# Two-layer trunk mixing mLSTM, gated linear attention, retention and squared-ReLU FFN

A Trainium2 kernel in Tile, and a series of changes to it. Each change is traced through the code, then its result is given.

The kernel runs two layers over 1024 tokens in two halves of 512, mostly keeping features on the 128 partitions. Projections are three-pass F32R matmuls on `hi` and `lo` parts held in `up` and `wp`, and the vector, scalar and GpSimd engines evacuate, normalise and square the results. Each call of `mixer` handles 256 tokens: gated linear attention builds its scores over seven block levels in `Pg`, and the three mixers carry their states in `Cst`, `Sg` and `Sr`. The residual stream lives in the DRAM tiles `hD`, first filled by `x_residual`. Ordering comes from tracked reads and writes of tiles, from slot release within each tag, and from a few explicit edges made by `after` and `behind`.

## The inputs

The reference program's inputs, by name, type and shape:

~~~text
x: float32 [1, 1024, 1024]
positions: int32 [1, 1024]
norm_pre_mix: float32 [2, 1024]
norm_post_mix: float32 [2, 1024]
norm_pre_ffn: float32 [2, 1024]
norm_post_ffn: float32 [2, 1024]
w_in: float32 [2, 1024, 3096]
mlstm_conv_w: float32 [2, 4, 512]
mlstm_i_bias: float32 [2, 4]
mlstm_f_bias: float32 [2, 4]
mlstm_norm: float32 [2, 512]
gla_w_up: float32 [2, 16, 128]
gla_gate_bias: float32 [2, 128]
gla_norm: float32 [2, 256]
ret_norm: float32 [2, 256]
w_out: float32 [2, 1024, 1024]
w_ff1: float32 [2, 1024, 4096]
w_ff2: float32 [2, 4096, 1024]
~~~

## The kernel

This version passes the check below. Parts that the changes do not touch are left out, as marked.

~~~python
import math
from contextlib import ExitStack
import numpy as np
import concourse.bass as bass
import concourse.tile as tile
from concourse import mybir
from concourse._compat import with_exitstack
F32 = mybir.dt.float32
F32R = mybir.dt.float32r
I32 = mybir.dt.int32
U8 = mybir.dt.uint8
AF = mybir.ActivationFunctionType
ALU = mybir.AluOpType
PSUM = bass.MemoryType.PSUM
DRAM = bass.MemoryType.DRAM
P = 128
D = 1024
T = 1024
DEPTH = 2
KT = D // P
NH = 2
TH = T // NH
NC = TH // P
QT = 256
EPS = 1e-6
DFF = 4 * D
LEVELS = (64, 32, 16, 8, 4, 2, 1)
VW = 516
BIG = 1e30
WPRIO = 6000
XPRIO = 8000
EPRIO = 9000
NPRIO = 2500
PROWS = 114
@with_exitstack
def hybrid_trunk(ctx, tc, a, out):
    nc = tc.nc
    V, S, G, PE = nc.vector, nc.scalar, nc.gpsimd, nc.tensor
    cp = ctx.enter_context(tc.tile_pool(name="cp", bufs=1))
    wp = ctx.enter_context(tc.tile_pool(name="wp", bufs=3))
    up = ctx.enter_context(tc.tile_pool(name="up", bufs=16))
    accp = ctx.enter_context(tc.tile_pool(name="accp", bufs=8))
    tp = ctx.enter_context(tc.tile_pool(name="tp", bufs=4))
    np_ = ctx.enter_context(tc.tile_pool(name="np_", bufs=2))
    m1 = ctx.enter_context(tc.tile_pool(name="m1", bufs=1))
    m2 = ctx.enter_context(tc.tile_pool(name="m2", bufs=2))
    dr = ctx.enter_context(tc.tile_pool(name="dr", bufs=1, space=DRAM))
    pd = ctx.enter_context(tc.tile_pool(name="pd", bufs=2, space=PSUM))
    psc = ctx.enter_context(tc.tile_pool(name="psc", bufs=2, space=PSUM))
    pac = ctx.enter_context(tc.tile_pool(name="pac", bufs=3, space=PSUM))
    ptr = ctx.enter_context(tc.tile_pool(name="ptr", bufs=1, space=PSUM))
    dma = nc.sync.dma_start
    def after(later, earlier):
        tc.add_manual_dep(later.ins, earlier.ins.name,
                          mybir.DependencyInfo(mybir.DependencyClass.Sync, mybir.DependencyReason.DATA), reason="order")
    def behind(later, earlier):
        tc.add_manual_dep(later.ins, earlier.ins.name,
                          mybir.DependencyInfo(mybir.DependencyClass.NoSync, mybir.DependencyReason.DATA), reason="order")
    def const(name, shape, dt=F32):
        t = cp.tile(shape, dt, tag=name, name=name)
        dma(out=t, in_=a[name])
        return t
    table0 = S.preload_act_table_set("natural_log_exp_and_others")
    ca = const("c_a", [P, 139])
    ident, fcol, hsel, gout = ca[:, 0:128], ca[:, 128:130], ca[:, 130:134], ca[:, 134:139]
    ones = cp.tile([P, P], F32, tag="ones", name="ones")
    G.memset(ones, 1.0)
    zeros = cp.tile([P, 1], F32, tag="zeros", name="zeros")
    G.memset(zeros, 0.0)
    epsc = cp.tile([P, 1], F32, tag="epsc", name="epsc")
    G.memset(epsc, EPS)
    onec = cp.tile([P, 1], F32, tag="onec", name="onec")
    G.memset(onec, 1.0)
    hD = [dr.tile([KT, P, TH], F32, tag=f"hD{h}", name=f"hD{h}") for h in range(NH)]
    pre_row = m1.tile([16, P], F32, tag="ge", name="pre_row", bufs=2)
    dma(out=pre_row, in_=a["norm_pre_mix"].rearrange("l (k p) -> (l k) p", p=P))
    prm = cp.tile([P, PROWS], F32, tag="prm", name="prm")
    pps = ptr.tile([P, 512], F32, tag="tr", name="pps0")
    PE.transpose(pps[:, 0:16], pre_row, ident[:16, :16])
    V.tensor_copy(out=prm[:, 0:16], in_=pps[:, 0:16])
    def load_params():
        prow = m1.tile([P, P], F32, tag="ge", name="prow", bufs=2)
        G.memset(prow, 0.0)
        for nm, r, n in (("norm_post_mix", 16, 16), ("norm_pre_ffn", 32, 16), ("norm_post_ffn", 48, 16),
                         ("mlstm_norm", 64, 8), ("gla_norm", 72, 4), ("ret_norm", 76, 4)):
            dma(out=prow[r:r + n, :], in_=a[nm].rearrange("l (k p) -> (l k) p", p=P))
        dma(out=prow[80:112, :], in_=a["mlstm_conv_w"].rearrange("l t (k p) -> (l t k) p", p=P))
        dma(out=prow[112:114, :], in_=a["gla_gate_bias"])
        pps = ptr.tile([P, 512], F32, tag="tr", name="pps1")
        PE.transpose(pps[:, 0:P], prow, ident)
        V.tensor_copy(out=prm[:, 16:PROWS], in_=pps[:, 16:PROWS])
# ... lines 92 to 101 left out
    ibs = cp.tile([4, DEPTH], F32, tag="ibs", name="ibs")
    fbs = cp.tile([4, DEPTH], F32, tag="fbs", name="fbs")
    ib = [ibs[:, l:l + 1] for l in range(DEPTH)]
    fb = [fbs[:, l:l + 1] for l in range(DEPTH)]
    def load_small():
        with nc.allow_non_contiguous_dma(reason="16 biases"):
            dma(out=ibs, in_=a["mlstm_i_bias"].rearrange("l h -> h l"))
            dma(out=fbs, in_=a["mlstm_f_bias"].rearrange("l h -> h l"))
    cosD = dr.tile([P, T], F32, tag="cosD", name="cosD")
    sinD = dr.tile([P, T], F32, tag="sinD", name="sinD")
    def rotary(hold):
        TWO_PI = 2.0 * math.pi
        C1 = 6.28125
        C2 = float(np.float32(TWO_PI - C1))
        C2 = float(np.frombuffer((np.frombuffer(np.float32(C2).tobytes(), np.uint32) & 0xFFFFF000).astype(np.uint32).tobytes(), np.float32)[0])
        C3 = float(np.float32(TWO_PI - C1 - C2))
        MAGIC = 12582912.0
        PI_LO = float(np.nextafter(np.float32(math.pi), np.float32(0)))
        halfpi = cp.tile([P, 1], F32, tag="halfpi", name="halfpi")
        G.memset(halfpi, math.pi / 2)
        posi = a["positions"]
        for s0 in range(0, T, 512):
            pi = accp.tile([P, 512], I32, tag="acc", name=f"pi{s0}")
            dma(out=pi, in_=posi[0:1, s0:s0 + 512].to_broadcast([P, 512]))
            ang = accp.tile([P, 512], F32, tag="acc", name=f"ang{s0}")
            conv = V.tensor_copy(out=ang, in_=pi)
            if hold is not None:
                after(conv, hold)
            V.tensor_scalar(out=ang, in0=ang, scalar1=fcol[:, 0:1], scalar2=None, op0=ALU.mult)
            kk = accp.tile([P, 512], F32, tag="acc", name=f"kk{s0}")
            V.tensor_scalar(out=kk, in0=ang, scalar1=1.0 / TWO_PI, scalar2=MAGIC, op0=ALU.mult, op1=ALU.add)
            V.tensor_scalar(out=kk, in0=kk, scalar1=-MAGIC, scalar2=None, op0=ALU.add)
            for cst in (C1, C2, C3):
                V.scalar_tensor_tensor(out=ang, in0=kk, scalar=-cst, in1=ang, op0=ALU.mult, op1=ALU.add)
            V.tensor_scalar(out=ang, in0=ang, scalar1=PI_LO, scalar2=-PI_LO, op0=ALU.min, op1=ALU.max)
            sn = accp.tile([P, 512], F32, tag="acc", name=f"sn{s0}")
            S.activation(out=sn, in_=ang, func=AF.Sin)
            V.tensor_scalar(out=sn, in0=sn, scalar1=fcol[:, 1:2], scalar2=None, op0=ALU.mult)
            dma(out=sinD[:, s0:s0 + 512], in_=sn)
            S.activation(out=ang, in_=ang, func=AF.Abs)
            cs = accp.tile([P, 512], F32, tag="acc", name=f"cs{s0}")
            last_sin = S.activation(out=cs, in_=ang, func=AF.Sin, scale=-1.0, bias=halfpi)
            dma(out=cosD[:, s0:s0 + 512], in_=cs)
        table = S.preload_act_table_set("natural_log_exp_and_others")
        after(table, last_sin)
    cb = cp.tile([P, 768], F32, tag="c_b", name="c_b")
    lmask, dm, gin = cb[:, 0:128], cb[:, 128:640], cb[:, 640:768]
    lvm = cp.tile([P, len(LEVELS) * 64], U8, tag="lvm", name="lvm")
    def load_masks():
        dma(out=cb, in_=a["c_b"])
        lvf = m1.tile([P, len(LEVELS) * 64], F32, tag="mqk", name="lvf")
        dma(out=lvf, in_=a["c_lvm"])
        V.tensor_copy(out=lvm, in_=lvf)
    def zeroed(name, shape):
        t = cp.tile(shape, F32, tag=name, name=name)
        G.memset(t, 0.0)
        return t
# ... lines 159 to 165 left out
    def wslot(src, n, name):
        with tc.high_priority(offset=WPRIO):
            raw = wp.tile([P, 4, 272], F32, tag="raw", name=f"r_{name}")
            dma(out=raw[:, :, :n], in_=src.rearrange("(k p) c -> p k c", p=P))
            hi = wp.tile([P, 4, 272], F32R, tag="whi", name=f"h_{name}")
            lo = wp.tile([P, 4, 272], F32R, tag="wlo", name=f"l_{name}")
# ... lines 172 to 174 left out
    def mm3(ps, ah, al, bh, bl, start, stop):
        PE.matmul(ps, al, bh, start=start, stop=False)
        PE.matmul(ps, ah, bl, start=False, stop=False)
        PE.matmul(ps, ah, bh, start=False, stop=stop)
    def split(src, name):
        hi = up.tile([P, TH], F32R, tag="uh", name=f"uh_{name}")
        lo = up.tile([P, TH], F32R, tag="ul", name=f"ul_{name}")
# ... lines 182 to 184 left out
    def fm_group(w, u, evac, name):
        nk = w.shape[0] // 512
        sl = [wslot(w[512 * k:512 * (k + 1), :], 256, f"{name}_{k}") for k in range(nk)]
        ps = [pd.tile([P, 512], F32, tag="d", name=f"d_{name}_{m}") for m in range(2)]
        for k in range(nk):
            for m in range(2):
                for j in range(4):
                    uh, ul = u[4 * k + j]
                    mm3(ps[m], sl[k][0][:, j, m * P:(m + 1) * P], sl[k][1][:, j, m * P:(m + 1) * P],
                        uh, ul, k == 0 and j == 0, k == nk - 1 and j == 3)
                if k == nk - 1:
                    with tc.high_priority(offset=EPRIO):
                        evac(m, ps[m])
    def tm_group(w, u, evac, name):
        n = w.shape[1]
        sl = [wslot(w[512 * k:512 * (k + 1), :], n, f"{name}_{k}") for k in range(2)]
        for c in range(NC):
            ps = pd.tile([P, 512], F32, tag="d", name=f"d_{name}_{c}")
# ... lines 203 to 209 left out
    def sumsq_add(ss, sq, first, eng=V):
        if first:
            return sq
        eng.tensor_tensor(out=ss, in0=ss, in1=sq, op=ALU.add)
        return ss
    def newton(r, v):
        V.tensor_tensor(out=v, in0=v, in1=r, op=ALU.mult)
        V.tensor_tensor(out=v, in0=v, in1=r, op=ALU.mult)
        V.tensor_scalar(out=v, in0=v, scalar1=-0.5, scalar2=1.5, op0=ALU.mult, op1=ALU.add)
        V.tensor_tensor(out=r, in0=r, in1=v, op=ALU.mult)
    def rstd_of(ss, name):
        ps = psc.tile([P, 512], F32, tag="sc", name=f"nps_{name}")
        PE.matmul(ps, ones, ss, start=True, stop=True)
        v = np_.tile([P, TH], F32, tag="nt", name=f"nv_{name}", bufs=3)
# ... lines 224 to 229 left out
    def square_sum(tiles, name):
        ss = None
        for kt in range(KT):
            if kt == 0:
                ss = np_.tile([P, TH], F32, tag="ss", name=f"ss_{name}", bufs=3)
                S.activation(out=ss, in_=tiles[0], func=AF.Square)
            else:
                sq = np_.tile([P, TH], F32, tag="nt", name=f"sq_{name}_{kt}", bufs=3)
# ... lines 238 to 240 left out
    def pre_norm(h, l, key, name):
        r = rstd_of(square_sum(h, name), name)
        u = []
        for kt in range(KT):
            w = np_.tile([P, TH], F32, tag="nt", name=f"w_{name}_{kt}", bufs=3)
# ... lines 246 to 248 left out
    def post_norm(half, acc, ss, l, key, name, store):
        r = rstd_of(ss, name)
        for kt in range(KT):
            hl = tp.tile([P, TH], F32, tag="hl", name=f"hl_{name}_{kt}", bufs=2)
# ... lines 253 to 258 left out
    class Proj:
        def __init__(self, l, half):
            n = f"{l}{half}"
            self.l, self.half, self.n = l, half, n
            self.fm = dr.tile([8, P, TH], F32, tag=f"pf{n}", name=f"pf{n}")
            self.v = dr.tile([TH, D], F32, tag=f"pv{n}", name=f"pv{n}")
            self.gate = dr.tile([8, P, TH], F32, tag=f"pg{n}", name=f"pg{n}")
            self.y = dr.tile([8, P, TH], F32, tag=f"py{n}", name=f"py{n}")
            self.gi = dr.tile([2, 2, 4, QT], F32, tag=f"gi{n}", name=f"gi{n}")
            self.gst = m2.tile([P, NC, 80], F32, tag="gst", name=f"gst{n}")
            G.memset(self.gst, 0.0)
    def gate_evac(pj, t0, silu):
        def f(m, ps):
            t = t0 + m
            nm = f"g{pj.n}_{t}"
            x = tp.tile([P, TH], F32, tag="tmp", name=f"gx_{nm}")
            S.copy(out=x, in_=ps)
            z = tp.tile([P, TH], F32, tag="tmp", name=f"gz_{nm}")
# ... lines 277 to 288 left out
    def in_groups(pj, u):
        l = pj.l
        w = a["w_in"][l]
        def fm(c0, t0):
            def ev(m, ps):
                x = tp.tile([P, TH], F32, tag="tmp", name=f"px{pj.n}_{t0 + m}")
                S.copy(out=x, in_=ps)
                dma(out=pj.fm[t0 + m], in_=x)
            return lambda: fm_group(w[:, c0:c0 + 256], u, ev, f"in{pj.n}_{c0}")
        def tm(c0, c1, v0, extra=()):
            def ev(c, ps):
                x = tp.tile([P, 256], F32, tag="tmp", name=f"pv{pj.n}_{c0}_{c}")
                S.copy(out=x, in_=ps[:, :256])
                dma(out=pj.v[c * P:(c + 1) * P, v0:v0 + 256], in_=x)
                for d0, s0, n in extra:
                    V.tensor_copy(out=pj.gst[:, c, d0:d0 + n], in_=ps[:, s0:s0 + n])
            return lambda: tm_group(w[:, c0:c1], u, ev, f"in{pj.n}_{c0}")
        def gate(c0, t0, silu):
            return lambda: fm_group(w[:, c0:c0 + 256], u, gate_evac(pj, t0, silu), f"in{pj.n}_{c0}")
# ... lines 308 to 316 left out
    def neg_softplus(x, e, name):
        S.activation(out=e, in_=x, func=AF.Abs)
        S.activation(out=e, in_=e, func=AF.Exp, scale=-1.0)
        S.activation(out=e, in_=e, func=AF.Ln, bias=onec[:x.shape[0]])
        V.scalar_tensor_tensor(out=x, in0=x, scalar=0.0, in1=e, op0=ALU.min, op1=ALU.subtract)
    def mixer(pj, prev, q):
# ... lines 323 to 331 left out
        ps = ptr.tile([P, 512], F32, tag="tr", name=f"rt{nm}")
        for c in range(2):
            PE.transpose(ps[:80, c * P:(c + 1) * P], pj.gst[:, c0 + c, :], ident)
        st = m1.tile([36, QT], F32, tag="st", name=f"st{nm}")
# ... lines 336 to 338 left out
        lf = m1.tile([4, QT], F32, tag="lf", name=f"lf{nm}")
        V.tensor_scalar(out=lf, in0=ps[32:36, :QT], scalar1=fb[l], scalar2=None, op0=ALU.add)
        gw = m1.tile([16, QT + P], F32, tag="ga", name=f"ga{nm}")
        dma(out=gw[:, QT:], in_=a["gla_w_up"][l])
        V.tensor_copy(out=gw[:, :QT], in_=ps[64:80, :QT])
        b = m1.tile([4, QT], F32, tag="b", name=f"b{nm}")
# ... lines 345 to 348 left out
        m = m2.tile([4, QT + 1], F32, tag="m", name=f"m{nm}")
# ... lines 350 to 355 left out
        gi = m1.tile([4, 2, QT], F32, tag="gi", name=f"gi{nm}")
        V.tensor_tensor(out=gi[:, 0, :], in0=m[:, 1:], in1=b, op=ALU.subtract)
        gv = gi.rearrange("h g (c t) -> h g c t", c=2)
        V.tensor_tensor(out=gv[:, 1], in0=m[:, 0:QT].rearrange("h (c t) -> h c t", c=2)[:, :, 0:1].to_broadcast([4, 2, P]),
                        in1=gv[:, 0], op=ALU.subtract)
        S.activation(out=gi[:, 1, :], in_=gi[:, 1, :], func=AF.Exp)
# ... lines 362 to 364 left out
        ps = ptr.tile([P, 512], F32, tag="tr", name=f"st{nm}")
        for c in range(2):
            PE.transpose(ps[:, c * 36:(c + 1) * 36], st[:, c * P:(c + 1) * P], ident[:36, :36])
        gT = m1.tile([P, 2, 36], F32, tag="gT", name=f"gT{nm}")
        V.tensor_copy(out=gT, in_=ps[:, :72].rearrange("p (c k) -> p c k", c=2))
        cv = m1.tile([P, 4, QT + 4], F32, tag="cv", name=f"cv{nm}")
# ... lines 371 to 379 left out
        mqk = m1.tile([P, 4, QT], F32, tag="mqk", name=f"mqk{nm}")
# ... lines 381 to 396 left out
        gqk = m1.tile([P, 2, QT], F32, tag="gqk", name=f"gqk{nm}")
# ... lines 398 to 400 left out
        ps = psc.tile([P, 512], F32, tag="sc", name=f"la{nm}")
        PE.matmul(ps[:, :QT], gw[:, QT:], gw[:, :QT], start=True, stop=True)
        la = m1.tile([P, QT], F32, tag="qe", name=f"la{nm}")
        S.activation(out=la, in_=ps[:, :QT], func=AF.Identity, bias=pcol(l, "gbias", 0))
        ge = m1.tile([P, QT], F32, tag="ge", name=f"ge{nm}", bufs=2)
        neg_softplus(la, ge, nm)
        B = m1.tile([P, QT], F32, tag="B", name=f"B{nm}")
        for c in range(2):
            cs = slice(c * P, (c + 1) * P)
            V.tensor_tensor_scan(out=B[:, cs], data0=la[:, cs], data1=zeros.to_broadcast([P, P]), initial=0.0, op0=ALU.add, op1=ALU.add)
        qk = m1.tile([P, QT], F32, tag="ge", name=f"qk{nm}", bufs=2)
        V.tensor_tensor(out=qk, in0=gq, in1=gk, op=ALU.mult)
        ps = psc.tile([P, 512], F32, tag="sc", name=f"dd{nm}")
        for c in range(2):
            PE.matmul(ps[:, 4 * c:4 * c + 4], qk[:, c * P:(c + 1) * P], hsel, start=True, stop=True)
        dd = m1.tile([P, 8], F32, tag="dd", name=f"dd{nm}")
        V.tensor_copy(out=dd, in_=ps[:, :8])
        Pg = m1.tile([P, 2, 4, P], F32, tag="Pg", name=f"Pg{nm}")
        Pg8 = Pg.rearrange("p c h t -> p (c h) t")
        G.tensor_tensor(out=Pg8, in0=ident.unsqueeze(1).to_broadcast([P, 8, P]), in1=dd.unsqueeze(2).to_broadcast([P, 8, P]), op=ALU.mult)
        def level_operands(li, s):
            nb = QT // (2 * s)
            Bv = B.rearrange("p (n w s) -> p n w s", w=2, s=s)
            ref = Bv[:, :, 0, s - 1:s].to_broadcast([P, nb, s])
            e = m1.tile([P, QT], F32, tag="ge", name=f"e{nm}_{s}", bufs=2)
            ev = e.rearrange("p (n w s) -> p n w s", w=2, s=s)
            V.tensor_tensor(out=ev[:, :, 0, :], in0=ref, in1=Bv[:, :, 0, :], op=ALU.subtract)
            V.tensor_tensor(out=ev[:, :, 1, :], in0=Bv[:, :, 1, :], in1=ref, op=ALU.subtract)
            S.activation(out=e, in_=e, func=AF.Exp, scale=1.0 / 16.0)
            qb, kb = Qg[li % 2], Kg[li % 2]
            gqv = gq.rearrange("p (n w s) -> p n w s", w=2, s=s)
            gkv = gk.rearrange("p (n w s) -> p n w s", w=2, s=s)
            for h in range(4):
                hs = slice(32 * h, 32 * h + 32)
                V.tensor_tensor(out=qb[hs, h, :].rearrange("p (n s) -> p n s", s=s), in0=gqv[hs, :, 1, :], in1=ev[hs, :, 1, :], op=ALU.mult)
            return V.tensor_tensor(out=kb.rearrange("p (n w s) -> p n w s", w=2, s=s)[:, :, 0, :], in0=gkv[:, :, 0, :], in1=ev[:, :, 0, :], op=ALU.mult)
        ready = level_operands(0, LEVELS[0])
        for li, s in enumerate(LEVELS):
            qb, kb = Qg[li % 2], Kg[li % 2]
            if li + 1 < len(LEVELS):
                ready = level_operands(li + 1, LEVELS[li + 1])
            ps = psc.tile([P, 512], F32, tag="sc", name=f"gs{nm}_{s}")
            for c in range(2):
                mm = PE.matmul(ps[:, c * 256:(c + 1) * 256], kb[:, c * P:(c + 1) * P], qb[:, :, c * 64:(c + 1) * 64], start=True, stop=True)
                if c == 0 and li + 1 < len(LEVELS):
                    behind(mm, ready)
            n2 = 64 // s
            V.copy_predicated(out=Pg.rearrange("p c h (n w s) -> p (c h) n w s", w=2, s=s)[:, :, :, 1, :],
                              mask=lvm[:, li * 64:(li + 1) * 64].rearrange("p (n s) -> p n s", s=s).unsqueeze(1).to_broadcast([P, 8, n2, s]),
                              data=ps.rearrange("p (k n s) -> p k n s", k=8, s=s))
        E1 = m1.tile([P, QT], F32, tag="E1", name=f"E1{nm}")
        S.activation(out=E1, in_=B, func=AF.Exp, scale=1.0 / 16.0)
        kd = m1.tile([P, QT], F32, tag="kd", name=f"kd{nm}")
        Bc = B.rearrange("p (c t) -> p c t", c=2)
        V.tensor_tensor(out=kd.rearrange("p (c t) -> p c t", c=2), in0=Bc[:, :, P - 1:P].to_broadcast([P, 2, P]), in1=Bc, op=ALU.subtract)
        S.activation(out=kd, in_=kd, func=AF.Exp, scale=1.0 / 16.0)
        V.tensor_tensor(out=kd, in0=kd, in1=gk, op=ALU.mult)
        qe = m1.tile([P, QT], F32, tag="qe", name=f"qe{nm}")
        V.tensor_tensor(out=qe, in0=gq, in1=E1, op=ALU.mult)
        rqk = m1.tile([P, 2, QT], F32, tag="rqk", name=f"rqk{nm}")
        dma(out=rqk, in_=src[:, 6:8, t0:t0 + QT])
        ct = m1.tile([P, 2, QT], F32, tag="k2", name=f"ct{nm}", bufs=3)
# ... lines 463 to 465 left out
        rot = m1.tile([P, 2, QT], F32, tag="k2", name=f"rot{nm}", bufs=3)
        V.stream_shuffle(out=rot, in_=rqk, mask=[(i + 16) % 32 for i in range(32)])
        V.tensor_tensor(out=rqk, in0=rqk, in1=ct[:, 0:1, :].to_broadcast([P, 2, QT]), op=ALU.mult)
        V.tensor_tensor(out=rot, in0=rot, in1=ct[:, 1:2, :].to_broadcast([P, 2, QT]), op=ALU.mult)
        V.tensor_tensor(out=rqk, in0=rqk, in1=rot, op=ALU.add)
        for c in range(2):
            cn = f"{nm}{c}"
            cs = slice(c * P, (c + 1) * P)
            tok = t0 + c * P
            vt = m2.tile([P, 1028], F32, tag="vt", name=f"vt{cn}")
# ... lines 476 to 479 left out
            Gb = m1.tile([P, 4, P], F32, tag="k2", name=f"Gb{cn}", bufs=3)
            dma(out=Gb, in_=pj.gi[q, 0][:, cs].unsqueeze(0).to_broadcast([P, 4, P]))
            isb = m1.tile([P, 2, P], F32, tag="isb", name=f"isb{cn}")
            for hh in range(2):
                dma(out=isb[64 * hh:64 * hh + 64], in_=pj.gi[q, 1].rearrange("(r x) t -> x r t", x=2)[hh, :, cs].unsqueeze(0).to_broadcast([64, 2, P]))
            for hh in range(2):
                hs = slice(64 * hh, 64 * hh + 64)
                S.copy(out=Qm.rearrange("p (r x) t -> p r x t", x=2)[hs, :, hh, :], in_=mqk[hs, 0:2, cs])
            psm = psc.tile([P, 512], F32, tag="sc", name=f"ms{cn}")
            for r in range(2):
                PE.matmul(psm[:, r * 256:(r + 1) * 256], mqk[:, 2 + r, cs], Qm[:, 2 * r:2 * r + 2, :], start=True, stop=True)
            E = m1.tile([P, 4, P], F32, tag="E", name=f"E{cn}", bufs=3)
            wk = m2.tile([P, 4], F32, tag="wk", name=f"wk{cn}")
# ... lines 493 to 498 left out
            qi = m1.tile([P, 2, P], F32, tag="qi", name=f"qi{cn}")
            V.tensor_tensor(out=qi, in0=mqk[:, 0:2, cs], in1=isb, op=ALU.mult)
            num = []
            for r in range(2):
                pn = pac.tile([P, 512], F32, tag="ac", name=f"mn{cn}_{r}")
                PE.matmul(pn[:, 0:258], qi[:, r, :], Cst[:, r, :], start=True, stop=False)
                for x in range(2):
                    h = 2 * r + x
                    PE.matmul(pn[:, x * 129:(x + 1) * 129], Pm[:, h, :], vm[:, h, :], start=False, stop=x == 1)
                num.append(pn)
            ps = ptr.tile([P, 512], F32, tag="tr", name=f"mk{cn}")
            for r in range(2):
                PE.transpose(ps[:, r * P:(r + 1) * P], mqk[:, 2 + r, cs], ident)
            kw = m1.tile([P, 4, 64], F32, tag="kt_", name=f"kw{cn}")
            V.tensor_tensor(out=kw, in0=ps[:, 0:256].rearrange("p (h d) -> p h d", h=4), in1=wk.unsqueeze(2).to_broadcast([P, 4, 64]), op=ALU.mult)
            for r in range(2):
                ps = ptr.tile([P, 512], F32, tag="tr", name=f"mu{cn}_{r}")
                PE.matmul(ps[:, 0:258], kw[:, 2 * r:2 * r + 2, :], vt[:, r * 258:(r + 1) * 258], start=True, stop=True)
                for x in range(2):
                    hs = slice(64 * x, 64 * x + 64)
                    es = slice(129 * x, 129 * x + 129)
                    V.scalar_tensor_tensor(out=Cst[hs, r, es], in0=Cst[hs, r, es], scalar=isb[hs, r, P - 1:P], in1=ps[hs, es], op0=ALU.mult, op1=ALU.add)
            for h in range(4):
                hs = slice(32 * h, 32 * h + 32)
                S.copy(out=Qr[hs, h, :], in_=rqk[hs, 0, cs])
            psr = psc.tile([P, 512], F32, tag="sc", name=f"rs{cn}")
            PE.matmul(psr, rqk[:, 1, cs], Qr, start=True, stop=True)
            Pr = m1.tile([P, 4, P], F32, tag="E", name=f"Pr{cn}", bufs=3)
            V.tensor_tensor(out=Pr, in0=psr.rearrange("p (h t) -> p h t", h=4), in1=dm.rearrange("p (h t) -> p h t", h=4), op=ALU.mult)
            qg = m1.tile([P, P], F32, tag="qg", name=f"qg{cn}")
            V.tensor_tensor(out=qg, in0=rqk[:, 0, cs], in1=gin, op=ALU.mult)
            gr = pac.tile([P, 512], F32, tag="ac", name=f"gr{cn}")
            PE.matmul(gr[:, 0:256], qe[:, cs], Sg, start=True, stop=False)
            for h in range(4):
                PE.matmul(gr[:, 64 * h:64 * h + 64], Pg[:, c, h, :], vt[:, VW + 64 * h:VW + 64 * h + 64], start=False, stop=False)
# ... lines 534 to 536 left out
            ps = ptr.tile([P, 512], F32, tag="tr", name=f"gk{cn}")
            PE.transpose(ps[:, 0:P], kd[:, cs], ident)
            PE.transpose(ps[:, P:2 * P], rqk[:, 1, cs], ident)
            kt_ = m1.tile([P, 2, P], F32, tag="kt_", name=f"kt{cn}")
            V.tensor_copy(out=kt_[:, 0, :], in_=ps[:, 0:P])
            V.tensor_tensor(out=kt_[:, 1, :].rearrange("p (h d) -> p h d", h=4), in0=ps[:, P:2 * P].rearrange("p (h d) -> p h d", h=4),
                            in1=gout[:, 0:4].unsqueeze(2).to_broadcast([P, 4, 32]), op=ALU.mult)
            ps = ptr.tile([P, 512], F32, tag="tr", name=f"gu{cn}")
            PE.matmul(ps[:, 0:256], kt_[:, 0, :], vt[:, VW:VW + 256], start=True, stop=True)
            PE.matmul(ps[:, 256:512], kt_[:, 1, :], vt[:, VW + 256:VW + 512], start=True, stop=True)
            for h in range(4):
                hs = slice(32 * h, 32 * h + 32)
                es = slice(64 * h, 64 * h + 64)
                V.scalar_tensor_tensor(out=Sg[hs, es], in0=Sg[hs, es], scalar=E1[hs, c * P + P - 1:c * P + P], in1=ps[hs, es], op0=ALU.mult, op1=ALU.add)
                V.scalar_tensor_tensor(out=Sr[hs, es], in0=Sr[hs, es], scalar=gout[hs, 4:5],
                                       in1=ps[hs, 256 + 64 * h:256 + 64 * h + 64], op0=ALU.mult, op1=ALU.add)
            sst = m2.tile([P, 12], F32, tag="sst", name=f"sst{cn}")
            y = [m2.tile([P, 4, P], F32, tag="yt", name=f"y{cn}{g}") for g in range(2)]
            rd = m2.tile([P, 8], F32, tag="rd", name=f"rd{cn}")
# ... lines 556 to 569 left out
            sc = m2.tile([P, 12], F32, tag="scl", name=f"scl{cn}")
            S.activation(out=sc, in_=sst, func=AF.Ln)
            S.activation(out=sc, in_=sc, func=AF.Exp, scale=-0.5)
            V.tensor_tensor(out=sst, in0=sst, in1=sc, op=ALU.mult)
            V.tensor_tensor(out=sst, in0=sst, in1=sc, op=ALU.mult)
            V.tensor_scalar(out=sst, in0=sst, scalar1=-0.5, scalar2=1.5, op0=ALU.mult, op1=ALU.add)
            V.tensor_tensor(out=sc, in0=sc, in1=sst, op=ALU.mult)
            V.tensor_tensor(out=sc[:, 0:4], in0=sc[:, 0:4], in1=rd[:, 4:8], op=ALU.mult)
            for r in range(2):
                V.tensor_tensor(out=y[0][:, 2 * r:2 * r + 2, :], in0=num[r][:, 0:258].rearrange("p (x e) -> p x e", x=2)[:, :, 0:128],
                                in1=sc[:, 2 * r:2 * r + 2].unsqueeze(2).to_broadcast([P, 2, P]), op=ALU.mult)
            V.tensor_tensor(out=y[1].rearrange("p k (x e) -> p (k x) e", x=2), in0=gr.rearrange("p (h e) -> p h e", h=8),
                            in1=sc[:, 4:12].unsqueeze(2).to_broadcast([P, 8, 64]), op=ALU.mult)
            for g in range(2):
                gt = m1.tile([P, 4, P], F32, tag="k2", name=f"gt{cn}{g}", bufs=3)
                dma(out=gt, in_=pj.gate.rearrange("k p t -> p k t")[:, 4 * g:4 * g + 4, tok:tok + P])
                ps = ptr.tile([P, 512], F32, tag="tr", name=f"yp{cn}{g}")
# ... lines 587 to 590 left out
    def mixer_tiles(n):
        ts_ = []
        for tag in ("mqk", "cv", "Pg"):
            t = m1.tile([P, 2, TH], F32, tag=tag, name=f"o{n}_{tag}")
            ts_ += [t[:, 0, :], t[:, 1, :]]
        for tag in ("gqk", "rqk"):
            t = m1.tile([P, TH], F32, tag=tag, name=f"o{n}_{tag}")
            ts_.append(t)
        return ts_
    def load_y(pj):
        n = pj.n
        y = []
        for kt in range(KT):
            hi = up.tile([P, TH], F32R, tag="uh", name=f"uh_y{n}_{kt}")
            lo = up.tile([P, TH], F32R, tag="ul", name=f"ul_y{n}_{kt}")
            dma(out=lo.bitcast(F32), in_=pj.y[kt])
            S.copy(out=hi, in_=lo.bitcast(F32))
            V.tensor_tensor(out=lo, in0=lo.bitcast(F32), in1=hi.bitcast(F32), op=ALU.subtract)
            y.append((hi, lo))
        return y
    def out_proj(pj, y, tiles=None):
        l, n = pj.l, pj.n
        acc = []
        ss = np_.tile([P, TH], F32, tag="ss", name=f"sso{n}", bufs=3)
        for g in range(4):
            def ev(m, ps):
                kt = 2 * g + m
                t = tiles[kt] if tiles else accp.tile([P, TH], F32, tag="acc", name=f"o{n}_{kt}")
                V.tensor_copy(out=t, in_=ps)
                acc.append(t)
                block_sq(ss, t, ps, kt)
            fm_group(a["w_out"][l][:, 256 * g:256 * (g + 1)], y, ev, f"out{n}_{g}")
        return acc, ss
    def block_sq(ss, src, ps, kt):
        if kt == 0:
            S.activation(out=ss, in_=src, func=AF.Square)
        else:
            S.activation(out=ps, in_=src, func=AF.Square)
            V.tensor_tensor(out=ss, in0=ss, in1=ps, op=ALU.add)
    def ffn_steps(l, half, u, late=False, done=None):
        n = f"{l}{half}"
        st = {"acc": [None] * KT, "ss": None}
        hid = {}
        NCH = DFF // 512
        def f1(c, g):
            def ev(m, ps):
                f = 2 * g + m
                nm = f"hid{n}_{c}_{f}"
                r = tp.tile([P, TH], F32, tag="tmp", name=f"r_{nm}")
                S.activation(out=r, in_=ps, func=AF.Relu)
                hi = up.tile([P, TH], F32R, tag="uh", name=f"h_{nm}")
                lo = up.tile([P, TH], F32R, tag="ul", name=f"l_{nm}")
                S.activation(out=hi, in_=r, func=AF.Square)
                G.tensor_tensor(out=r, in0=r, in1=r, op=ALU.mult)
                V.tensor_tensor(out=lo, in0=r, in1=hi.bitcast(F32), op=ALU.subtract)
                hid[(c, f)] = (hi, lo)
            col = 512 * c + 256 * g
            fm_group(a["w_ff1"][l][:, col:col + 256], u, ev, f"f1{n}_{c}_{g}")
        def f2(c, g):
            def ev(m, ps):
                kt = 2 * g + m
                if c == 0:
                    t = accp.tile([P, TH], F32, tag="acc", name=f"f{n}_{kt}")
                    V.tensor_copy(out=t, in_=ps)
                    st["acc"][kt] = t
                else:
                    t = st["acc"][kt]
                    V.tensor_tensor(out=t, in0=t, in1=ps, op=ALU.add)
                if c == NCH - 1:
                    if kt == 0:
                        st["ss"] = np_.tile([P, TH], F32, tag="ss", name=f"ssf{n}", bufs=3)
                    block_sq(st["ss"], t, ps, kt)
                    if done:
                        done(kt, t)
            fm_group(a["w_ff2"][l][512 * c:512 * (c + 1), 256 * g:256 * (g + 1)], [hid[(c, f)] for f in range(4)], ev, f"f2{n}_{c}_{g}")
        steps = [lambda: f1(0, 0), lambda: f1(0, 1)]
        for c in range(NCH):
            if c + 1 < NCH:
                steps.append(lambda c=c: f1(c + 1, 0))
            if late and c + 2 == NCH:
                steps.append(lambda c=c: f1(c + 1, 1))
            for g in range(4):
                steps.append(lambda c=c, g=g: f2(c, g))
            if c + 1 < NCH and not (late and c + 2 == NCH):
                steps.append(lambda c=c: f1(c + 1, 1))
        return steps, st
    def run(steps):
        for s in steps:
            s()
    x_last = []
    def x_norm(h):
        u = [(up.tile([P, TH], F32R, tag="uh", name=f"uh_x{h}_{kt}"), up.tile([P, TH], F32R, tag="ul", name=f"ul_x{h}_{kt}"))
             for kt in range(KT)]
        for c in range(NC):
            n = f"{h}_{c}"
            cs = slice(c * P, (c + 1) * P)
            xt = m1.tile([P, D], F32, tag="Pg" if c % 2 else "cv", name=f"xin{n}")
            r0 = h * TH + c * P
            with tc.high_priority(offset=XPRIO):
                dma(out=xt, in_=a["x"][0, r0:r0 + P, :])
            pool, tag = (pac, "ac") if c % 2 else (psc, "sc")
            ps = [pool.tile([P, 512], F32, tag=tag, name=f"xps{n}_{g}") for g in range(2)]
            st = m2.tile([P, 12], F32, tag="sst", name=f"xst{n}")
            for g in range(2):
                S.activation(out=ps[g], in_=xt[:, 512 * g:512 * (g + 1)], func=AF.Square, accum_out=st[:, g:g + 1])
            v, r = st[:, 2:3], st[:, 3:4]
            V.tensor_tensor(out=v, in0=st[:, 0:1], in1=st[:, 1:2], op=ALU.add)
            V.tensor_scalar(out=v, in0=v, scalar1=1.0 / D, scalar2=EPS, op0=ALU.mult, op1=ALU.add)
            S.activation(out=r, in_=v, func=AF.Ln)
            S.activation(out=r, in_=r, func=AF.Exp, scale=-0.5)
            newton(r, v)
            V.tensor_scalar(out=xt, in0=xt, scalar1=r, scalar2=None, op0=ALU.mult)
            for g in range(2):
                w = np_.tile([P, 4, P], F32, tag="nt", name=f"xw{n}_{g}", bufs=3)
                for j in range(4):
                    kt = 4 * g + j
                    PE.transpose(ps[g][:, j * P:(j + 1) * P], xt[:, kt * P:(kt + 1) * P], ident)
                for j in range(4):
                    kt = 4 * g + j
                    uh, ul = u[kt]
                    if j % 2:
                        V.tensor_scalar(out=w[:, j, :], in0=ps[g][:, j * P:(j + 1) * P], scalar1=pcol(0, "pre_mix", kt), scalar2=None, op0=ALU.mult)
                    else:
                        S.mul(out=w[:, j, :], in_=ps[g][:, j * P:(j + 1) * P], mul=pcol(0, "pre_mix", kt))
                    S.copy(out=uh[:, cs], in_=w[:, j, :])
                    x_last.append(V.tensor_tensor(out=ul[:, cs], in0=w[:, j, :], in1=uh[:, cs].bitcast(F32), op=ALU.subtract))
        return u
    def x_residual(h):
        for c in range(NC):
            n = f"{h}_{c}"
            xt = m1.tile([P, D], F32, tag="Pg" if c % 2 else "cv", name=f"xr{n}")
            r0 = h * TH + c * P
            dma(out=xt, in_=a["x"][0, r0:r0 + P, :])
            for g in range(2):
                ps = psc.tile([P, 512], F32, tag="sc", name=f"xrp{n}_{g}")
                for j in range(4):
                    kt = 4 * g + j
                    PE.transpose(ps[:, j * P:(j + 1) * P], xt[:, kt * P:(kt + 1) * P], ident)
                w = np_.tile([P, 4, P], F32, tag="nt", name=f"xrw{n}_{g}", bufs=3)
                S.copy(out=w, in_=ps.rearrange("p (k t) -> p k t", k=4))
                dma(out=hD[h].rearrange("k p t -> p k t")[:, 4 * g:4 * g + 4, c * P:(c + 1) * P], in_=w)
# ... lines 732 to 734 left out
    def mix_norms(l, half, acc, ss):
        with tc.high_priority(offset=NPRIO):
            h = post_norm(half, acc, ss, l, "post_mix", f"pm{l}{half}", True)
            return pre_norm(h, l, "pre_ffn", f"uf{l}{half}"), h
    def ffn_norms(l, half, st):
        with tc.high_priority(offset=NPRIO):
            h = post_norm(half, st["acc"], st["ss"], l, "post_ffn", f"pf{l}{half}", l + 1 < DEPTH)
            if l + 1 < DEPTH:
                return pre_norm(h, l + 1, "pre_mix", f"u{l + 1}{half}")
        final(half, h)
        return None
    def final(half, h):
        for c in range(NC):
            ot = m1.tile([P, D], F32, tag="Pg" if c % 2 else "cv", name=f"ot{half}_{c}")
            for g in range(2):
                ps = psc.tile([P, 512], F32, tag="sc", name=f"ops{half}_{c}_{g}")
# ... lines 751 to 754 left out
                else:
                    S.copy(out=ot[:, :512], in_=ps)
            r0 = half * TH + c * P
            dma(out=out[0, r0:r0 + P, :], in_=ot)
    def residual_tokens(h):
        ht = []
        for c in range(NC):
            if c < 2:
                t = m2.tile([P, D], F32, tag="vt", name=f"ht{c}")
                ht.append([t[:, 0:512], t[:, 512:D]])
            else:
                ht.append([m1.tile([P, 512], F32, tag=("k2", "E")[c - 2], name=f"ht{c}_{g}", bufs=3) for g in range(2)])
            for g in range(2):
                ps = psc.tile([P, 512], F32, tag="sc", name=f"hps{c}_{g}")
                for j in range(4):
                    PE.transpose(ps[:, j * P:(j + 1) * P], h[4 * g + j][:, c * P:(c + 1) * P], ident)
                S.copy(out=ht[c][g], in_=ps)
        return ht
    def last_norm(l, ht):
        bank = [[None] * NC, [None] * NC]
        src = [[None] * NC, [None] * NC]
        def done(kt, t):
            g, j = divmod(kt, 4)
            S.mul(out=t, in_=t, mul=pcol(l, "post_ffn", kt))
            for c in range(NC):
                if j == 0:
                    pool, tag = ((pac, "ac"), (pac, "ac"), (pac, "ac"), (ptr, "tr"))[c] if g == 0 else \
                        ((psc, "sc"), (psc, "sc"), (pac, "ac"), (pac, "ac"))[c]
                    bank[g][c] = pool.tile([P, 512], F32, tag=tag, name=f"fin{g}_{c}")
                PE.transpose(bank[g][c][:, j * P:(j + 1) * P], t[:, c * P:(c + 1) * P], ident)
                if j == 3:
                    if g == 0:
                        src[g][c] = tp.tile([P, 512], F32, tag="tmp", name=f"fins{c}")
                        S.copy(out=src[g][c], in_=bank[g][c])
                    else:
                        src[g][c] = bank[g][c]
        def finish(half, ss):
            ps = ptr.tile([P, 512], F32, tag="tr", name="fss")
            for c in range(NC):
                PE.matmul(ps[:, c:c + 1], ss[:, c * P:(c + 1) * P], ones[:, 0:1], start=True, stop=True)
            v = m2.tile([P, NC], F32, tag="sst", name="fv")
            r = m2.tile([P, NC], F32, tag="scl", name="fr")
            V.tensor_scalar(out=v, in0=ps[:, 0:NC], scalar1=1.0 / D, scalar2=EPS, op0=ALU.mult, op1=ALU.add)
            S.activation(out=r, in_=v, func=AF.Ln)
            S.activation(out=r, in_=r, func=AF.Exp, scale=-0.5)
            newton(r, v)
            for c in range(NC):
                r0 = half * TH + c * P
                for g in range(2):
                    o = ht[c][g]
                    V.scalar_tensor_tensor(out=o, in0=src[g][c], scalar=r[:, c:c + 1], in1=o, op0=ALU.mult, op1=ALU.add)
                    dma(out=out[0, r0:r0 + P, 512 * g:512 * (g + 1)], in_=o)
        return done, finish
    pj[0, 0] = Proj(0, 0)
    main, gates = in_groups(pj[0, 0], u[0])
    load_small()
    run(main[:2])
    load_params()
    load_masks()
    u[1] = x_norm(1)
    x_residual(0)
    x_residual(1)
    rotary(x_last[-1])
    run(main[2:] + gates)
    for q in range(2):
        mixer(pj[0, 0], None, q)
    pj[0, 1] = Proj(0, 1)
    main, gates = in_groups(pj[0, 1], u[1])
    run(main)
    o = out_proj(pj[0, 0], load_y(pj[0, 0]))
    uf0, _ = mix_norms(0, 0, *o)
    run(gates)
    for q in range(2):
        mixer(pj[0, 1], pj[0, 0], q)
    steps, st = ffn_steps(0, 0, uf0)
    run(steps)
    y = load_y(pj[0, 1])
    u[0] = ffn_norms(0, 0, st)
# ... lines 833 to 835 left out
    main, gates = in_groups(pj[1, 0], u[0])
    run(main + gates)
    for q in range(2):
        mixer(pj[1, 0], None, q)
    steps, st = ffn_steps(0, 1, uf1)
    run(steps)
    y = load_y(pj[1, 0])
    u[1] = ffn_norms(0, 1, st)
# ... lines 844 to 846 left out
    main, gates = in_groups(pj[1, 1], u[1])
    run(main + gates)
    for q in range(2):
        mixer(pj[1, 1], pj[1, 0], q)
    steps, st = ffn_steps(1, 0, uf0, late=True)
    run(steps[:-7])
    o = out_proj(pj[1, 1], load_y(pj[1, 1]), mixer_tiles("11"))
    run(steps[-7:])
    uf1, h = mix_norms(1, 1, *o)
    done, finish = last_norm(1, residual_tokens(h))
    ffn_norms(1, 0, st)
    steps, st = ffn_steps(1, 1, uf1, done=done)
    run(steps)
    finish(1, st["ss"])
def _constants():
# ... lines 862 to 866 left out
    lg = np.log1p(-np.exp2(-5.0 - np.arange(4))).astype(np.float32).astype(np.float64)
    sc = 32.0 ** -0.5
    dm = np.where(j <= i, 1.0, 0.0)[:, None, :] * np.exp(np.maximum(i - j, 0)[:, None, :] * lg[None, :, None]) * sc
    gin = np.exp((i + 1) * lg[p // 32][:, None])
    gout = np.exp((P - 1 - p)[:, None] * lg[None, :]) * sc
    gout = np.concatenate([gout, np.exp(P * lg[p // 32])[:, None]], 1)
    hsel = p[:, None] // 32 == np.arange(4)[None, :]
    c = {"c_a": np.concatenate([np.eye(P), freq, hsel, gout], 1).astype(np.float32),
         "c_b": np.concatenate([lmask, dm.reshape(P, 4 * P), gin], 1).astype(np.float32)}
    m = np.zeros((P, len(LEVELS), 64), np.float32)
    for li, s in enumerate(LEVELS):
        x = np.arange(64)
        blk = x // s
        m[:, li, :] = (p[:, None] // s == 2 * blk[None, :])
    c["c_lvm"] = m.reshape(P, -1)
    return c
_INS = ["x", "positions", "norm_pre_mix", "norm_post_mix", "norm_pre_ffn", "norm_post_ffn", "w_in",
        "mlstm_conv_w", "mlstm_i_bias", "mlstm_f_bias", "mlstm_norm", "gla_w_up", "gla_gate_bias",
        "gla_norm", "ret_norm", "w_out", "w_ff1", "w_ff2"]
def _build(arrays):
# ... lines 887 to 889 left out
    for name, arr in arrays.items():
        aps[name] = nc.dram_tensor(f"in_{name}_dram", arr.shape, mybir.dt.from_np(arr.dtype), kind="ExternalInput").ap()
    out = nc.dram_tensor("out_0_dram", (1, T, D), F32, kind="ExternalOutput").ap()
    with tile.TileContext(nc) as tc:
        hybrid_trunk(tc, aps, out)
    return nc
# ... lines 896 to 903 left out
~~~

## The check

Each version is built for the chip and then run in the instruction-level simulator with its race detector on. The run must end, and the outputs must be finite and agree with the reference within bounds. A version can fail by a data race (a PSUM bank conflict among them), a semaphore race, a deadlock, NaN or inf, wrong values, a read of memory that it has not written, or a refusal by the build. The simulator fills memory that was never written with NaN and refuses most reads of bytes that still belong to an earlier tile. Tile gives a tile its slot at its first write; tiles of one tag take their slots in the order in which the code first writes them, while other ready work may be reordered; a deadlock over slots is found when the kernel is built.

## Change 1, to the kernel above

~~~diff
--- before.py
+++ after.py
@@ -439,15 +439,18 @@
             qb, kb = Qg[li % 2], Kg[li % 2]
             if li + 1 < len(LEVELS):
                 ready = level_operands(li + 1, LEVELS[li + 1])
-            ps = psc.tile([P, 512], F32, tag="sc", name=f"gs{nm}_{s}")
-            for c in range(2):
-                mm = PE.matmul(ps[:, c * 256:(c + 1) * 256], kb[:, c * P:(c + 1) * P], qb[:, :, c * 64:(c + 1) * 64], start=True, stop=True)
-                if c == 0 and li + 1 < len(LEVELS):
-                    behind(mm, ready)
             n2 = 64 // s
-            V.copy_predicated(out=Pg.rearrange("p c h (n w s) -> p (c h) n w s", w=2, s=s)[:, :, :, 1, :],
-                              mask=lvm[:, li * 64:(li + 1) * 64].rearrange("p (n s) -> p n s", s=s).unsqueeze(1).to_broadcast([P, 8, n2, s]),
-                              data=ps.rearrange("p (k n s) -> p k n s", k=8, s=s))
+            for g in range(2):
+                ps = psc.tile([P, 512], F32, tag="sc", name=f"gs{nm}_{s}_{g}")
+                hs = slice(64 * g, 64 * g + 64)
+                for c in range(2):
+                    mm = PE.matmul(ps[:, c * 128:(c + 1) * 128], kb[hs, c * P:(c + 1) * P], qb[hs, 2 * g:2 * g + 2, c * 64:(c + 1) * 64], start=True, stop=True)
+                    if c == 0 and g == 0 and li + 1 < len(LEVELS):
+                        behind(mm, ready)
+                for c in range(2):
+                    V.copy_predicated(out=Pg[:, c, 2 * g:2 * g + 2, :].rearrange("p h (n w s) -> p h n w s", w=2, s=s)[:, :, :, 1, :],
+                              mask=lvm[:, li * 64:(li + 1) * 64].rearrange("p (n s) -> p n s", s=s).unsqueeze(1).to_broadcast([P, 2, n2, s]),
+                              data=ps[:, 128 * c:128 * c + 128].rearrange("p (k n s) -> p k n s", k=2, s=s))
         E1 = m1.tile([P, QT], F32, tag="E1", name=f"E1{nm}")
         S.activation(out=E1, in_=B, func=AF.Exp, scale=1.0 / 16.0)
         kd = m1.tile([P, QT], F32, tag="kd", name=f"kd{nm}")
~~~

The change splits each level's score matmuls into two head pairs, each contracting 64 partitions into its own ps tile, with one copy_predicated per pair and chunk. Two things are to be checked: whether matmuls from the two partition halves of kb and qb write different PSUM banks, and whether each copy_predicated pairs the columns of ps with the matching chunk and heads of Pg.

Each `ps` is a [128, 512] F32 tile, 2 KiB per partition, so it is one whole bank, and `psc` has two slots. Pair `g` reads rows 64g to 64g+63 of `kb` and `qb`, the rows in which `level_operands` writes heads 2g and 2g+1, so the two pairs are two row tiles of the array. The Trainium skill's PSUM page leaves it to software to keep different row tiles off one bank. Here the two chunks of one tile come from the same rows. The other pair has its own tile, and a slot passes on only after both matmuls and both `copy_predicated` of its tile are done. No bank is written from both halves at once.

Chunk `c` fills `ps[:, c * 128:(c + 1) * 128]` from `qb[hs, 2 * g:2 * g + 2, c * 64:(c + 1) * 64]`, head first and then 64 queries. The copy reads the same 128 columns as 2 heads of `n2 * s` = 64 and writes `Pg[:, c, 2 * g:2 * g + 2, :]` at w = 1. Four copies of 2 heads cover the 8 chunk-head blocks under the one mask, and columns 256 to 511 are never read.

Verdict: it passes the check.

Result: the version passed the check.

## Change 2, to the kernel above

~~~diff
--- before.py
+++ after.py
@@ -441,9 +441,11 @@
                 ready = level_operands(li + 1, LEVELS[li + 1])
             ps = psc.tile([P, 512], F32, tag="sc", name=f"gs{nm}_{s}")
             for c in range(2):
-                mm = PE.matmul(ps[:, c * 256:(c + 1) * 256], kb[:, c * P:(c + 1) * P], qb[:, :, c * 64:(c + 1) * 64], start=True, stop=True)
-                if c == 0 and li + 1 < len(LEVELS):
-                    behind(mm, ready)
+                for h in range(4):
+                    hs = slice(32 * h, 32 * h + 32)
+                    mm = PE.matmul(ps[:, c * 256 + 64 * h:c * 256 + 64 * h + 64], kb[hs, c * P:(c + 1) * P], qb[hs, h, c * 64:(c + 1) * 64], start=True, stop=True)
+                    if c == 0 and h == 0 and li + 1 < len(LEVELS):
+                        behind(mm, ready)
             n2 = 64 // s
             V.copy_predicated(out=Pg.rearrange("p c h (n w s) -> p (c h) n w s", w=2, s=s)[:, :, :, 1, :],
                               mask=lvm[:, li * 64:(li + 1) * 64].rearrange("p (n s) -> p n s", s=s).unsqueeze(1).to_broadcast([P, 8, n2, s]),
~~~

The change replaces each level's matmul per chunk by four, one per head, each contracting that head's 32 partitions into 64 columns of the shared ps. Two things are to be checked: whether the 32 rows of qb and kb in hs hold head h's whole contraction, and whether matmuls from different row groups never write the PSUM bank of ps at the same time.

`level_operands` writes head `h` into `qb[hs, h, :]` with `hs = slice(32 * h, 32 * h + 32)`, and `kb` holds that head's keys in the same 32 rows. Each new matmul therefore contracts the whole head. Its 64 columns start at `c * 256 + 64 * h`, which is block k = 4c + h of the `copy_predicated` view. The arithmetic of the scores holds.

All four matmuls of a chunk write one `ps`, a [128, 512] F32 tile that is a single bank, and each writes all 128 partitions of it. Their stationary operands start at partitions 0, 32, 64 and 96, so they are four row tiles. The Trainium skill's TensorE page says that such matmuls run concurrently, starting about 4 ns apart, so starting and ending in program order does not keep their writes apart. `behind` makes a NoSync edge to the vector engine's `ready`, for c = 0 and h = 0 only; no wait stands between the heads. At the first level, s = 64, the h = 1 matmul writes the bank of `gs` while the h = 0 matmul may still be writing it. The skill's PSUM page records this as a collision error at 4 or more columns, and here there are 64.

Verdict: it fails with a data race.

Result: the version failed with a data race.

~~~text
PsumBankConflict: PSUM bank conflict (core 0): PE WRITE(gs000_64_1994) and the earlier PE WRITE(gs000_64_1994) both use PSUM bank 2, partitions 0-31, and nothing orders them: the earlier instruction is PE instruction #1015 and engine PE is only synchronized with PE instructions through #979. PSUM collision: two Tensor Engine matmuls from different row tiles (stationary operands at SBUF partitions 0 and 32, tiling mode 32x128) write the same PSUM bank quadrant (partitions 0-127 and 0-127) without ordering. The PE array runs different row tiles of one tiling mode concurrently; on trn2 this is NRT error 1004 (PSUM_COLLISION) at 4 or more fp32 columns per matmul and silently wrong sums at 1-2 columns. Order the two with a semaphore wait, or put them on different banks. (neuron-cc's scheduler fences such pairs, in a pass concourse does not run; Tile serializes the accesses to each PSUM bank.)
[cut]
~~~

## Change 3, to the kernel above

~~~diff
--- before.py
+++ after.py
@@ -616,7 +616,7 @@
             def ev(m, ps):
                 kt = 2 * g + m
                 t = tiles[kt] if tiles else accp.tile([P, TH], F32, tag="acc", name=f"o{n}_{kt}")
-                V.tensor_copy(out=t, in_=ps)
+                S.copy(out=t, in_=ps)
                 acc.append(t)
                 block_sq(ss, t, ps, kt)
             fm_group(a["w_out"][l][:, 256 * g:256 * (g + 1)], y, ev, f"out{n}_{g}")
~~~

The change moves the copy of each out_proj result from ps to t from the vector engine to the scalar engine. Two things are to be checked: whether S.copy has read ps and filled t before block_sq reads t and overwrites ps, and whether each t, from accp or mixer_tiles, gets its slot without waiting on work behind that copy.

`S.copy(out=t, in_=ps)` reads the F32 bank that `fm_group` has just finished and writes `t`. `block_sq(ss, t, ps, kt)` then squares `t` on the same engine, into `ss` for `kt` 0 and into `ps` for the other seven, and `V.tensor_tensor` adds `ps` into `ss`. The square reads what the copy writes and, for those seven, overwrites what the copy reads. Both are tracked dependencies on `t` and `ps`, so the square waits for the copy and the vector add waits for the square. The values are the same F32 sums as before the move.

In `out_proj(pj[0, 0], ...)` the eight `t` come from `accp`, whose tag `acc` has 8 slots. Their earlier holders there are the tiles of `rotary`, whose last readers are `rotary`'s own instructions. In `out_proj(pj[1, 1], ...)` the `t` are views of five `m1` tiles, tags `mqk`, `cv`, `Pg`, `gqk` and `rqk`, last used by the mixer calls earlier in the code. The calls for `pj[0, 1]` and `pj[1, 0]` are in lines left out; the `acc` tiles in front of them are those of `ffn_steps`, read by an `ffn_norms` call placed earlier. No holder's last reader needs a result of the `out_proj` call that takes its slot, so the copy never waits for work that waits for it.

Verdict: it passes the check.

Result: the version passed the check.

## Change 4, on top of change 1

~~~diff
--- before.py
+++ after.py
@@ -61,7 +61,8 @@
         dma(out=t, in_=a[name])
         return t
     table0 = S.preload_act_table_set("natural_log_exp_and_others")
-    ca = const("c_a", [P, 139])
+    with tc.high_priority(offset=XPRIO):
+        ca = const("c_a", [P, 139])
     ident, fcol, hsel, gout = ca[:, 0:128], ca[:, 128:130], ca[:, 130:134], ca[:, 134:139]
     ones = cp.tile([P, P], F32, tag="ones", name="ones")
     G.memset(ones, 1.0)
~~~

The change issues the load of c_a inside tc.high_priority with offset XPRIO, in the version whose level matmuls are split into head pairs. Two things are to be checked: whether the two ps tiles per level still take and release the sc slots of psc without a cyclic wait, and whether every reader of ident, fcol, hsel and gout waits until ca is loaded.

`psc` has two `sc` slots, and the version it starts from takes two tiles per level, 14 over the seven `LEVELS`. A tile's first writer is its c = 0 matmul, and its last readers are its two `copy_predicated`. Those copies need their own two matmuls, `lvm` and `Pg`. `Pg` needs `ident` and `dd`, and the `sc` tile behind `dd` is emptied by `V.tensor_copy(out=dd, in_=ps[:, :8])`, which stands ahead of every level in the code. `level_operands` uses only the vector and scalar engines and takes no `sc` slot. The `Qg` and `Kg` buffers that it rewrites were last read by matmuls of two levels earlier or of an earlier `mixer` call, and `behind` points from the g = 0 matmul to it. Every release rests on work earlier in the code, so no circle forms.

`ca` has its own tag in `cp`, one tile in one slot, and its DMA reads only the input `a["c_a"]`. Raising its priority by `XPRIO` adds no wait and takes no `sc` slot. `ident`, `fcol`, `hsel` and `gout` are views of that tile, so the transposes, the `hsel` matmuls, the build of `Pg` and the state updates each depend on the DMA's completion.

Verdict: it passes the check.

Result: the version passed the check.
